# A change to a kernel

A Trainium2 kernel in raw Bass. Each change is traced through the code before it is run; then its result is given, and at the end why.

## The inputs

From the reference program:

~~~python
D_MODEL = 1024
BATCH = 1
SEQ = 128
DEPTH = 1
DEC_BATCH = 1
DEC_SEQ = 512
PAST_LEN = 128
GRID_W = 64
HEAD_DIM = 64
N_Q_HEADS = 8
N_KV_HEADS = 2
GQA_GROUP = N_Q_HEADS // N_KV_HEADS
D_ATTN = N_Q_HEADS * HEAD_DIM
D_KV = N_KV_HEADS * HEAD_DIM
RWKV_HEAD = 64
N_RWKV_HEADS = 8
D_RWKV = N_RWKV_HEADS * RWKV_HEAD
DECAY_LORA = 32
AAA_LORA = 32
GATE_LORA = 96
D_RWKV_IN = 3 * D_RWKV + 2 * DECAY_LORA + 2 * AAA_LORA + GATE_LORA
D_IN = D_ATTN + 2 * D_KV + D_RWKV_IN
D_MIX = D_ATTN + D_RWKV
RWKV_SPLITS = [D_RWKV, 2 * D_RWKV, 3 * D_RWKV, 3 * D_RWKV + 2 * DECAY_LORA, 3 * D_RWKV + 2 * DECAY_LORA + 2 * AAA_LORA]
N_GROUPS = 4
EXPERTS_PER_GROUP = 4
N_EXPERTS = N_GROUPS * EXPERTS_PER_GROUP
TOP_K_FINE = 2
D_EXPERT = 512
Q_BLOCK = 128
ROPE_THETA = 10000.0
NORM_EPS = 1e-6
GN_EPS = 64e-5
DECAY_SCALE = 0.6065306597
kernel_name = 'hymba_gqa_rwkv7_hmoe_diffusion_step'
~~~

The reference program's inputs, by name, type and shape:

~~~text
x_prompt: float32 [1, 128, 1024]
x_sample: float32 [1, 512, 1024]
cache_k: float32 [1, 1, 128, 2, 64]
cache_v: float32 [1, 1, 128, 2, 64]
state_rwkv: float32 [1, 1, 2, 8, 64, 64]
c: float32 [1, 1024]
c_ctx: float32 [1024]
w_mod: float32 [1, 1024, 6144]
b_mod: float32 [1, 6144]
norm1_g: float32 [1, 1024]
norm2_g: float32 [1, 1024]
w_in: float32 [1, 1024, 2528]
mu_shift: float32 [1, 2, 1760]
q_norm_g: float32 [1, 64]
k_norm_g: float32 [1, 64]
w0: float32 [1, 2, 512]
w_lora_up: float32 [1, 2, 32, 512]
a0: float32 [1, 2, 512]
a_lora_up: float32 [1, 2, 32, 512]
g_lora_up: float32 [1, 96, 512]
k_k: float32 [1, 512]
k_a: float32 [1, 512]
r_k: float32 [1, 8, 64]
ln_x_g: float32 [1, 512]
ln_x_b: float32 [1, 512]
w_out: float32 [1, 1024, 1024]
router_c: float32 [1, 1024, 4]
router_c_b: float32 [1, 4]
router_f: float32 [1, 1024, 16]
router_f_b: float32 [1, 16]
exp_gate: float32 [1, 16, 1024, 512]
exp_up: float32 [1, 16, 1024, 512]
exp_down: float32 [1, 16, 512, 1024]
~~~

## The kernel

This version passes the check below. Parts that the changes do not touch are left out, as marked.

~~~python
from contextlib import ExitStack
import numpy as np
import concourse.bass as bass
from concourse import mybir
F32 = mybir.dt.float32
I32 = mybir.dt.int32
ACT = mybir.ActivationFunctionType
ALU = mybir.AluOpType
AX = mybir.AxisListType
P = 128
D = 1024
KT = D // P
T_CTX, T_LAT = 128, 512
T = T_CTX + T_LAT
NTT = T // P
# ... lines 16 to 19 left out
D_QKV = D_ATTN + 2 * D_KV
PAST = 128
D_RWKV = 512
NC4 = D_RWKV // P
LORA_IN = 128
GATE_LORA = 96
NET = 14
C = 64
NCH = T // C
DS = 0.6065306597
LEVELS = 6
NG, EPG, NE = 4, 4, 16
# ... lines 32 to 34 left out
GN_EPS = 64e-5
GRID_W = 64
BIG = 3.0e38
_CONST = {}
# ... lines 39 to 45 stand in the diff
        at += n
    return at
NCONST = _const_cols()
def const_table():
    out = np.zeros((P, NCONST), np.float32)
    def put(name, value):
        a, n = _CONST[name]
        out[:, a:a + n] = np.asarray(value, np.float32).reshape(P, n)
    q = np.arange(P)
    half, pos = q // C, q % C
    put("ident", np.eye(P))
    put("istack", pos[:, None] == np.arange(C)[None])
    put("ones", np.ones((P, P)))
# ... lines 59 to 69 stand in the diff
    tt = np.arange(C)[None]
    put("mstrict", np.stack([tt > s, tt < s], 1))
    put("mincl", np.stack([tt >= s, tt <= s], 1))
    put("mnegincl", -np.stack([tt >= s, tt <= s], 1).astype(np.float32))
    hh = HD // 2
    inv = (10000.0 ** (-np.arange(0, hh, 2, dtype=np.float32) / hh)).astype(np.float32)
    tok = np.arange(T_LAT)
    rc = np.zeros((T_LAT, HD), np.float32)
    rs = np.zeros((T_LAT, HD), np.float32)
# ... lines 79 to 92 left out
class Chain:
    def __init__(self, eng, sem):
        self.eng, self.sem, self.n = eng, sem, 0
    def __call__(self, ins):
        self.n += 1
        ins.then_inc(self.sem, 1)
        self.eng.wait_ge(self.sem, self.n)
def build(nc, x_prompt, x_sample, cache_k, cache_v, state_rwkv, c, c_ctx, w_mod, b_mod, norm1_g, norm2_g, w_in,
# ... lines 101 to 104 left out
    with ctx:
        phase_sems = []
        def sem(name):
            one = nc.alloc_semaphore(name)
            phase_sems.append(one)
            return one
        top = [0]
        arena = ctx.enter_context(nc.sbuf_tensor("arena", [P, 53000], F32))
        ps = ctx.enter_context(nc.psum_tensor("ps", [P, 8, 512], F32))
        def view(at, *shape):
            n = int(np.prod(shape))
            assert at + n <= 53000, (at, n)
            v = arena[:, at:at + n]
            if len(shape) == 1:
                return v
            names = "abcdef"[:len(shape)]
            return v.rearrange("p (%s) -> p %s" % (" ".join(names), " ".join(names)), **dict(zip(names, shape)))
        def take(*shape):
            v = view(top[0], *shape)
            top[0] += int(np.prod(shape))
            return v
        const = take(NCONST)
        def cst(name, *shape):
            a, n = _CONST[name]
            v = const[:, a:a + n]
            if len(shape) < 2:
                return v
            names = "abcdef"[:len(shape)]
# ... lines 133 to 139 stand in the diff
        mu = take(2, NET)
        mu_c0 = take(NET)
        w0v, a0v = take(2, NC4), take(2, NC4)
        kkv, kav, ka1v, rkv, lngv, lnbv = (take(NC4) for _ in range(6))
# ... lines 144 to 155 left out
        CB = top[0]
        rws = view(CB, NET, T)
        qkv = view(CB + NET * T, NTT, D_QKV)
        R = CB + NET * T + NTT * D_QKV
# ... lines 160 to 163 left out
        at = R
# ... lines 165 to 177 left out
        ld_const, ld_x, ld_small, ld_ring0, ld_ring1, ld_ring2 = (
            sem(n) for n in ("ld_const", "ld_x", "ld_small", "ld_ring0", "ld_ring1", "ld_ring2"))
        ld_ring = [ld_ring0, ld_ring1, ld_ring2]
        ring_used, lora_zero, cond_ready, cond_sig = sem("ring_used"), sem("lora_zero"), sem("cond_ready"), sem("cond_sig")
        mu_ready = sem("mu_ready")
        modrow_mm, modrow_ok, bc_mm, bc_ok = sem("modrow_mm"), sem("modrow_ok"), sem("bc_mm"), sem("bc_ok")
        ld_bg = sem("ld_bg")
        ssq_ok, var_ok, std_ok, h_ok, hT_mm, hT_ok = (sem(n) for n in ("ssq_ok", "var_ok", "std_ok", "h_ok", "hT_mm", "hT_ok"))
        qkv_mm, q_ok, kv_ok, rw_mm, raw_ok, shift_ok = (sem(n) for n in ("qkv_mm", "q_ok", "kv_ok", "rw_mm", "raw_ok", "shift_ok"))
        st_cv, raw_zero = sem("st_cv"), sem("raw_zero")
        dve1, act1, pool1 = sem("dve1"), sem("act1"), sem("pool1")
# ... lines 189 to 210 left out
        with nc.Block() as block:
# ... lines 212 to 230 left out
            def _(act):
# ... lines 232 to 252 left out
                for j in range(4):
                    for cc in range(2):
                        act.wait_ge(bc_mm, n + 1)
                        dst = (shift1 if j < 2 else gain1)[:, cc, 512 * (j % 2):512 * (j % 2 + 1)]
# ... lines 257 to 280 left out
            def _(dve):
# ... lines 282 to 284 left out
                for z in range(2):
                    for m, lo, hi in ((P, 0, NET - 1), (GATE_LORA, NET - 1, NET)):
                        ins = dve.tensor_tensor(mu_c0[0:m, lo:hi], mu_c0[0:m, lo:hi], mu[0:m, z, lo:hi], ALU.subtract)
# ... lines 288 to 318 left out
                for e in range(NET):
                    m = P if e < NET - 1 else GATE_LORA
                    dve.wait_ge(raw_ok, e + 1)
                    r_, o = raw[0:m, e % 2, :], rws[0:m, e, :]
                    for k, off in ((0, 0), (1, 2)):
                        for (a, b), base in (((0, T_CTX), 0), ((T_CTX, T), T_CTX + 1)):
                            ins = dve.scalar_tensor_tensor(o[:, a:b], r_[:, base + off:base + off + b - a],
# ... lines 326 to 389 left out
        at = R
# ... lines 391 to 409 left out
        with nc.Block() as block:
# ... lines 411 to 425 left out
            def _(dve):
# ... lines 427 to 432 left out
                for tt in range(NTT):
# ... lines 434 to 452 left out
                    for k in range(4):
                        ins = dve.tensor_tensor(o4[:, :, k, :], x4[:, :, k ^ 1, :],
# ... lines 455 to 476 left out
            def _(act):
# ... lines 478 to 488 left out
                for n, (tt, h) in enumerate(units + [(0, 0)]):
# ... lines 490 to 497 left out
                    if n >= 1:
# ... lines 499 to 503 left out
                        act.activation(probT[:, m % 2, 0:wm],
                                       ps[:, 4:6, :].rearrange("p b n -> p (b n)")[:, 0:wm], ACT.Copy).then_inc(pt_ok, 1)
                for tt in range(NTT):
                    act.wait_ge(aT_mm, tt + 1)
                    act.activation(attnT[:, :, tt * P:(tt + 1) * P], ps[:, tt % 2, :].rearrange("p (j t) -> p j t", t=P),
                                   ACT.Copy).then_inc(aT_ok, 1)
# ... lines 510 to 573 left out
        chm = view(R, 2, 4, NC4, T)
        bonus = view(R + 8 * NC4 * T, NC4, T)
        at = R + 9 * NC4 * T
        t_cs, t_csm, t_e, t_em, t_ei, t_kd, t_b, t_x, t_rk = (view(at + i * T, T) for i in range(9)); at += 9 * T
# ... lines 578 to 583 stand in the diff
             "lact_ok", "wl_mm", "sig_ok", "kk_ok", "ksq_ok", "n_mm", "n_ok", "nstd_ok", "rk_ok", "bo_mm", "bo_ok",
             "cs_ok", "csm_ok", "exps_ok", "ops_done", "st_bo", "dve3", "act3"))
        def two_banks(b, m=P):
# ... lines 587 to 589 left out
        with nc.Block() as block:
# ... lines 591 to 596 left out
            def _(pe):
                pe.wait_ge(lact_ok, 1)
                n = 0
                for c4 in range(NC4):
                    for j in range(4):
                        if n >= 2:
                            pe.wait_ge(sig_ok, n - 1)
                        for hf in range(2):
                            mm = pe.matmul(ps[:, 2 * (n % 2) + hf, 0:T // 2], lorabd[:, j, c4 * P:(c4 + 1) * P],
# ... lines 606 to 611 stand in the diff
                        pe.wait_ge(n_ok, c4)
                    for hf in range(2):
                        mm = pe.matmul(ps[:, 4 + hf, 0:T // 2], blockones, ksq[:, c4, hf * T // 2:(hf + 1) * T // 2], start=True, stop=True)
                    mm.then_inc(n_mm, 1)
                    pe.wait_ge(rk_ok, c4 + 1)
# ... lines 617 to 622 left out
            def _(act):
# ... lines 624 to 627 left out
                for c4 in range(NC4):
                    for j in range(4):
                        act.wait_ge(wl_mm, n + 1)
                        dst = chm[:, j % 2, B_ if j < 2 else K_, c4, :]
# ... lines 632 to 637 stand in the diff
                for c4 in range(NC4):
                    for z in (1, 0):
                        act.wait_ge(csm_ok, n + 1)
                        act.activation(t_e, t_cs, ACT.Exp, scale=-DS)
                        act.activation(t_em, t_csm, ACT.Exp, scale=-DS)
                        act.activation(t_ei, t_cs, ACT.Exp, scale=DS)
                        last = C - 1 if z == 0 else 0
                        act.activation(pc_all[:, z, c4, :], t_cs.rearrange("p (c t) -> p c t", t=C)[:, :, last],
                                       ACT.Exp, scale=-DS).then_inc(exps_ok, 1)
                        n += 1
            @block.vector
            def _(dve):
                ch = Chain(dve, dve3)
                for c4 in range(NC4):
# ... lines 652 to 656 left out
                    dve.scalar_tensor_tensor(t_rk, rws[:, c4, :], rkv[:, c4:c4 + 1], rws[:, 4 + c4, :], ALU.mult, ALU.mult).then_inc(rk_ok, 1)
# ... lines 658 to 660 left out
                    dve.tensor_tensor(halves(bonus[:, c4, :]), two_banks(6), halves(rws[:, 8 + c4, :]), ALU.mult).then_inc(bo_ok, 1)
# ... lines 662 to 664 left out
                dve.wait_ge(sig_ok, 4 * NC4)
                n = 0
                for c4 in range(NC4):
                    kk, r_, k_ = chm[:, 0, A_, c4, :], rws[:, c4, :], rws[:, 4 + c4, :]
                    for z in (1, 0):
# ... lines 670 to 685 left out
                        dve.tensor_tensor(chm[:, z, B_, c4, :], t_b, t_ei, ALU.mult)
                        dve.tensor_tensor(chm[:, z, K_, c4, :], t_kd, t_ei, ALU.mult)
                        dve.tensor_tensor(chm[:, z, R_, c4, :], r_, t_e, ALU.mult)
                        ch(dve.tensor_tensor(chm[:, z, A_, c4, :], kk, t_em, ALU.mult))
                        n += 1
        with nc.Block() as block:
# ... lines 692 to 737 stand in the diff
            f = t0 // C
            return eng.snap((i + f) * size), eng.snap((i * -1 + (f + n - 1)) * size)
# ... lines 740 to 746 stand in the diff
                sp.wait_ge(so_ok, 1)
                for z in range(2):
                    for p in range(2):
                        sp.dma_start(new_state[0, 0, z].rearrange("(j p) v k -> p v j k", p=2)[p], rows(stage_out[:, z], p)).then_inc(st_state, 16)
# ... lines 751 to 940 stand in the diff
                        dve.wait_ge(si_mm, 1)
                        dve.tensor_copy(S, ps[:, 6:8, 0:NC4 * C].rearrange("p z (j n) -> p z j n", j=NC4)).then_inc(si_ok, 1)
                    with dve.Fori(0, n) as i:
# ... lines 944 to 983 stand in the diff
        catT = view(CB, 2 * NC4, T)
        h2T = catT
# ... lines 986 to 1011 stand in the diff
        mxc, m2c, gsum, m1f, m2f, e2 = (small_view(NTT) for _ in range(6))
        eqc, ghot, expc, lsel, eq1, hot1, l2, hot2 = (small_view(NTT, 4) for _ in range(8))
        prod = small_view(NTT, NE)
# ... lines 1015 to 1019 left out
        (ld_ring20, ld_ring21, ld_ring22, ld_in5, ld_rows5, used2, mr_mm, mr_ok, mb_mm, mb_ok, gm_ok, gsq_ok, gv_ok,
         gs_ok, yn_ok, yT_mm, g_mm, cat_ok, mix_mm, x2_ok, ss_ok, v2_ok, sd2_ok, h2_ok, h2T_mm, h2T_ok, lg_mm, lgs_ok,
         ec_ok, ex_ok, d2_ok, e2_ok, m_ok, rank_mm, slot_ok, scattered, dve5, act5) = (sem(n) for n in (
# ... lines 1023 to 1028 left out
        with nc.Block() as block:
            @block.sync
            def _(sp):
                for n, src in enumerate(chunk2):
                    if n >= 3:
                        sp.wait_ge(used2, n - 2)
                    sp.dma_start(ring2[:, n % 3], src.rearrange("(k p) n -> p k n", p=P)).then_inc(ld_ring2[n % 3], 16)
# ... lines 1036 to 1046 left out
            def _(act):
# ... lines 1048 to 1058 left out
                act.activation(yn, yacc, ACT.Square).then_inc(gsq_ok, 1)
# ... lines 1060 to 1062 left out
                for j in range(8):
                    for cc in range(2):
                        act.wait_ge(mb_mm, n + 1)
                        act.activation(mods2[j // 2][:, cc, 512 * (j % 2):512 * (j % 2 + 1)], ps[:, 6 + n % 2, :], ACT.Copy).then_inc(mb_ok, 1)
                        n += 1
                ch = Chain(act, act5)
                for tt in range(NTT):
                    act.wait_ge(x2_ok, tt + 1)
                    ins = act.activation(ps[:, 4:6, :], xs2[:, tt, :].rearrange("p (b n) -> p b n", b=2), ACT.Square, accum_out=ssq[:, tt:tt + 1])
                    ins.then_inc(ss_ok, 1)
# ... lines 1073 to 1075 left out
                for tt in range(NTT):
                    act.wait_ge(h2T_mm, tt + 1)
                    b = 2 * (tt % 2)
                    act.activation(h2T[:, :, tt * P:(tt + 1) * P],
                                   ps[:, b:b + 2, :].rearrange("p b (k t) -> p (b k) t", t=P), ACT.Copy).then_inc(h2T_ok, 1)
# ... lines 1081 to 1159 left out
            def _(dve):
# ... lines 1161 to 1163 left out
                ya = yacc.rearrange("p a b c -> p (a b) c")
# ... lines 1165 to 1232 left out
                for g in range(NG):
                    ins = dve.tensor_tensor(p4[:, :, g, :], logits[:, :, NG + 4 * g:NG + 4 * g + 4],
# ... lines 1235 to 1246 left out
                for E_, hot in ((E1, hot1), (E2, hot2)):
                    for g in range(NG):
                        ins = dve.tensor_tensor(E_[:, :, 4 * g:4 * g + 4], hot, ghot[:, :, g:g + 1].to_broadcast([P, NTT, 4]), ALU.mult)
# ... lines 1250 to 1269 left out
        at = CB
# ... lines 1271 to 1412 left out
        with nc.Block() as block:
# ... lines 1414 to 1431 left out
            def _(sp):
                for tt in range(NTT):
                    sp.wait_ge(y7, tt + 1)
                    dst = y_prompt[0] if tt == 0 else y_sample[0, (tt - 1) * P:tt * P, :]
# ... lines 1436 to 1460 left out
~~~

## The check

Each version is built for the chip and then run in the instruction-level simulator with its race detector on. The run must end, and the outputs must be finite and agree with the reference within bounds. A version can fail by a data race, a semaphore race, a deadlock, NaN or inf, wrong values, a read of memory that it has not written, or a refusal by the build. The simulator fills memory that was never written with NaN and refuses most reads of bytes that still belong to an earlier tile. The race detector takes semaphore waits and drains, with what follows from them, as order. Queue order serves between TensorE's matmuls and transposes, except in the row-tile case below; on another engine it does not order a compute instruction's write after an earlier compute instruction's read, whatever the distance. It also counts as data races, when nothing orders them, two engines on one PSUM bank and 32-partition quadrant, reads included; two matmuls from different row tiles of one tiling mode into one bank and quadrant; and two Pool instructions in which different Q7 cores both read or both write the same 16 partitions, the cores being counted from each operand's start partition. A wait on an engine's compute instruction covers its earlier compute instructions. Most reads of SBUF or PSUM bytes last written under another tensor's name are refused, padding included.

## Change 1, to the kernel above

~~~diff
--- before.py
+++ after.py
@@ -39,7 +39,7 @@
 def _const_cols():
     at = 0
     for name, n in (("ident", P), ("istack", C), ("ones", P), ("blockones", P), ("stricttri", P),
-                    ("levels", 2 * LEVELS * P), ("mstrict", 2 * C), ("mincl", 2 * C), ("mnegincl", 2 * C),
+                    ("levels", 2 * LEVELS * C), ("mstrict", 2 * C), ("mincl", 2 * C), ("mnegincl", 2 * C),
                     ("rope_c", 4 * HD), ("rope_s", 4 * HD), ("scanmask", T), ("sel", 2 * P),
                     ("prio", 4), ("tile_iota", NT)):
         _CONST[name] = (at, n)
@@ -59,11 +59,11 @@
     same = half[:, None] == half[None]
     put("blockones", same)
     put("stricttri", q[:, None] < q[None])
-    s, t = pos[:, None], pos[None]
-    lev = np.zeros((P, 2, LEVELS, P))
+    s, t = pos[:, None], np.arange(C)[None]
+    lev = np.zeros((P, 2, LEVELS, C))
     for j in range(LEVELS):
         m = 2 ** j
-        near = same & (s // (2 * m) == t // (2 * m)) & (s // m != t // m)
+        near = (s // (2 * m) == t // (2 * m)) & (s // m != t // m)
         lev[:, 0, j] = -1.0 * (near & (t > s))
         lev[:, 1, j] = -1.0 * (near & (t < s))
     put("levels", lev)
@@ -133,7 +133,7 @@
             return v.rearrange("p (%s) -> p %s" % (" ".join(names), " ".join(names)), **dict(zip(names, shape)))
         ident, istack, ones, blockones = cst("ident"), cst("istack"), cst("ones"), cst("blockones")
         stricttri = cst("stricttri")
-        levels = cst("levels", 2, LEVELS, P)
+        levels = cst("levels", 2, LEVELS, C)
         mstrict, mincl, mnegincl = cst("mstrict", 2, C), cst("mincl", 2, C), cst("mnegincl", 2, C)
         rope_c, rope_s = cst("rope_c", 4, HD), cst("rope_s", 4, HD)
         scanmask, sel = cst("scanmask"), cst("sel", 2, P)
@@ -578,6 +578,8 @@
         ksq = view(at, NC4, T)
         assert at + NC4 * T <= 53000, at
         A_, R_, B_, K_ = range(4)
+        vt = view(CB + NET * T, NCH, NC4, C)
+        vt_mm, vt_ok = sem("vt_mm"), sem("vt_ok")
         lora_in, gate_in = rws[:, 12, :], rws[:, 13, :]
         (lact_ok, wl_mm, sig_ok, kk_ok, ksq_ok, n_mm, n_ok, nstd_ok, rk_ok, bo_mm, bo_ok, cs_ok, csm_ok, exps_ok,
          ops_done, st_bo, dve3, act3) = (sem(n) for n in (
@@ -606,6 +608,17 @@
                                            lora_in[:, hf * T // 2:(hf + 1) * T // 2], start=True, stop=True)
                         mm.then_inc(wl_mm, 1)
                         n += 1
+                for ch_i in range(NCH):
+                    b = 2 * (ch_i % 2)
+                    if ch_i >= 2:
+                        pe.wait_ge(vt_ok, ch_i - 1)
+                    else:
+                        pe.wait_ge(sig_ok, 4 * NC4)
+                    for j in range(NC4):
+                        for p in range(2):
+                            r_ = slice(64 * p, 64 * p + 64)
+                            mm = pe.matmul(ps[r_, b, j * C:(j + 1) * C], rws[r_, 8 + j, ch_i * C:(ch_i + 1) * C], istack[r_, :], start=True, stop=True)
+                    mm.then_inc(vt_mm, 1)
                 for c4 in range(NC4):
                     pe.wait_ge(ksq_ok, c4 + 1)
                     if c4 >= 1:
@@ -632,6 +645,9 @@
                         bias = (w0v if j < 2 else a0v)[:, j % 2, c4:c4 + 1]
                         act.activation(halves(dst), two_banks(2 * (n % 2)), ACT.Sigmoid, bias=bias).then_inc(sig_ok, 1)
                         n += 1
+                for ch_i in range(NCH):
+                    act.wait_ge(vt_mm, ch_i + 1)
+                    act.activation(vt[:, ch_i], ps[:, 2 * (ch_i % 2), 0:NC4 * C].rearrange("p (j n) -> p j n", j=NC4), ACT.Copy).then_inc(vt_ok, 1)
                 act.wait_ge(n_ok, NC4)
                 act.activation(ksq, ksq, ACT.Sqrt).then_inc(nstd_ok, 1)
                 n = 0
@@ -692,46 +708,50 @@
             @block.gpsimd
             def _(pool):
                 nc.clear_and_free_semaphores(phase_sems)
-        BDC = NC4 * P
-        bdin = view(CB, 2, 5, NC4, P)
-        at = CB + NET * T
-        yacc = view(at, NCH, NC4, C); at += NCH * NC4 * C
+        at = CB
+        bdin = view(at, 2, 2, NC4, P); at += 4 * NC4 * P
+        ari = view(at, 2, NC4, 3, C); at += 6 * NC4 * C
+        ars = view(at, 2, 2, NC4, C); at += 4 * NC4 * C
+        assert at <= CB + 8 * T
+        at = CB + NET * T + NCH * NC4 * C
         S = view(at, 2, NC4, C); at += 2 * NC4 * C
         Vc = view(at, 2, NC4, C); at += 2 * NC4 * C
         assert at <= R
         at = R + 8 * NC4 * T
-        LTb = view(at, 2, NC4, P); at += 2 * BDC
-        Lm = view(at, 2, 2, NC4, P)
-        stage_in = view(at, 2, NC4, C)
-        stage_out = view(at + 512, 2, NC4, C)
-        at += 4 * BDC
-        bdout0 = at
-        MTb, RKb, RBb, Ktb, Btb = (view(at + i * 2 * BDC, 2, NC4, P) for i in range(5)); at += 10 * BDC
-        Zb, XTb = view(at, 2, NC4, P), view(at + 2 * BDC, 2, NC4, P); at += 4 * BDC
-        bdout1 = at
-        Xc, XTc, Zc = (view(at + i * 2 * NC4 * C, 2, NC4, C) for i in range(3)); at += 6 * NC4 * C
-        RHc, Uc = Zc, XTc
+        HC = 2 * NC4 * C
+        LTc = view(at, 2, NC4, C); at += HC
+        Lm = view(at, 2, 2, NC4, C); at += 2 * HC
+        MTc, RKc, RBc, Ktc, Btc, Xc, XTc, Zc, Uc, stage_in, stage_out = (view(at + i * HC, 2, NC4, C) for i in range(11))
+        at += 11 * HC
+        yacc = view(at, NCH, NC4, C); at += NCH * NC4 * C
+        RHc = Zc
         assert at <= 53000, at
         N_CTX = T_CTX // C
         spans = ((0, N_CTX, 0), (T_CTX, T_LAT // C, N_CTX))
+        LV = LEVELS - 1
         def sems(*names):
             return [[sem(f"{n}_{d}") for d in ("fwd", "bwd")] for n in names]
-        (bdg, bds, lm_ok, gB, gK, gT, w_mm, xt_mm, xq_mm, rhs_mm, u_mm, y_mm, sn_mm, lt_ok, rb_ok, rk_ok, tr_ok, z_ok,
-         xt_ok, xc_ok, rh_ok, uc_ok, y_ok, s_add, s_ok) = sems(
-            "bd_bkv", "bd_ar", "lm_ok", "gram_b", "gram_k", "gram_t", "w_mm", "xt_mm", "xq_mm", "rhs_mm", "u_mm",
-            "y_mm", "sn_mm", "lt_ok", "rb_ok", "rk_ok", "tr_ok", "z_ok", "xt_ok", "xc_ok", "rh_ok", "uc_ok", "y_ok",
-            "s_add", "s_ok")
+        (bdg, bds, lm_ok, xt1_ok, gB, gK, lg_mm4, w_mm, xt_mm, xq_mm, rhs_mm, u_mm, y_mm, sn_mm, lt_ok, rb_ok, rk_ok,
+         vc_ok, x1_tmp, x1_ok, z_ok, xt_ok, xc_ok, rh_ok, uc_ok, y_ok, s_add, s_ok) = sems(
+            "bd_bk", "ar_seq", "lm_ok", "xt1_ok", "gram_b", "gram_k", "gram_l", "w_mm", "xt_mm", "xq_mm", "rhs_mm", "u_mm",
+            "y_mm", "sn_mm", "lt_ok", "rb_ok", "rk_ok", "vc_ok", "x1_tmp", "x1_ok", "z_ok", "xt_ok", "xc_ok", "rh_ok",
+            "uc_ok", "y_ok", "s_add", "s_ok")
         zero4, half_ok, ld_state, st_state, so_mm, si_mm, so_ok, si_ok = (sem(n) for n in (
             "zero4", "half_ok", "ld_state", "st_state", "state_out_mm", "state_in_mm", "state_out_ok", "state_in_ok"))
-        GB, GK, GT, GV = 0, 1, 2, 3
+        GB, GK = 0, 2
+        W4, X4 = 4, 6
         def start_counts(eng, *pairs):
             for pair in pairs:
                 for one in pair:
                     eng.nop().then_inc(one, 1)
-        def quarter(bank, first=0):
-            return ps[:, bank, first:first + NC4 * C].rearrange("p (j n) -> p j n", j=NC4)
-        def diag(v, p):
-            return v[64 * p:64 * p + 64, :, 64 * p:64 * p + 64]
+        def settle(eng):
+            eng.wait_ge(zero4, 4)
+        def quarter(bank):
+            return ps[:, bank, 0:NC4 * C].rearrange("p (j n) -> p j n", j=NC4)
+        def gram(bank, k):
+            return ps[:, bank:bank + 2, 0:6 * C].rearrange("p b (j n) -> p b j n", j=2)[:, :, :, k * C:(k + 1) * C]
+        def by2(v):
+            return v.rearrange("p (b j) n -> p b j n", b=2)
         def rows(v, p):
             return v[64 * p:64 * p + 64]
         def chunks(eng, i, t0, n, size=C):
@@ -740,7 +760,6 @@
         with nc.Block() as block:
             @block.sync
             def _(sp):
-                sp.wait_ge(so_mm, 1)
                 for z in range(2):
                     for p in range(2):
                         sp.dma_start(rows(stage_in[:, z], p), state_rwkv[0, 0, z].rearrange("(j p) v k -> p v j k", p=2)[p]).then_inc(ld_state, 16)
@@ -751,190 +770,156 @@
                 sp.wait_ge(st_state, 64)
             @block.gpsimd
             def _(pool):
-                pool.memset(view(CB, 10 * BDC), 0.0).then_inc(zero4, 1)
-                pool.memset(LTb, 0.0).then_inc(zero4, 1)
-                pool.memset(view(bdout0, bdout1 - bdout0), 0.0).then_inc(zero4, 1)
+                pool.memset(bdin, 0.0).then_inc(zero4, 1)
+                pool.tensor_copy(ari[:, :, :, 2, :].rearrange("p z j n -> p (z j) n"), istack.unsqueeze(1).to_broadcast([P, 2 * NC4, C])).then_inc(zero4, 1)
                 pool.memset(S, 0.0).then_inc(zero4, 1)
                 pool.memset(yacc, 0.0).then_inc(zero4, 1)
-                pool.wait_ge(zero4, 5)
-                start_counts(pool, bdg, bds, lm_ok)
+                pool.wait_ge(zero4, 4)
+                start_counts(pool, bdg, bds, lm_ok, xt1_ok)
                 for t0, n, s0 in spans:
-                    if t0:
-                        pool.wait_ge(st_state, 64)
-                        pool.wait_ge(si_mm, 1)
                     with pool.Fori(0, n) as i:
                         s = i + s0
                         tok = chunks(pool, i, t0, n)
                         for z in range(2):
-                            pool.wait_ge(gT[z], s + 1)
+                            pool.wait_ge(gK[z], s + 1)
+                            pool.wait_ge(lg_mm4[z], s + 1)
                             for p in range(2):
+                                settle(pool)
                                 r_ = slice(64 * p, 64 * p + 64)
-                                pool.tensor_copy(bdin[r_, z, 2:4, :, 64 * p:64 * p + 64].rearrange("p a j t -> p (a j) t"),
-                                                 chm[r_, z, 2:4, :, bass.ds(tok[z], C)].rearrange("p a j t -> p (a j) t"))
-                                ins = pool.tensor_copy(diag(bdin[:, z, 4], p), rws[r_, 8:12, bass.ds(tok[z], C)])
-                                if p == 0:
-                                    ins.then_inc(half_ok, 1)
-                                    pool.wait_ge(half_ok, s * 4 + z + 1)
+                                ins = pool.tensor_copy(bdin[r_, z, :, :, 64 * p:64 * p + 64].rearrange("p a j t -> p (a j) t"),
+                                                       chm[r_, z, 2:4, :, bass.ds(tok[z], C)].rearrange("p a j t -> p (a j) t"))
+                                ins.then_inc(half_ok, 1)
+                                pool.wait_ge(half_ok, s * 4 + 2 * z + p + 1)
+                            settle(pool)
+                            for a in range(2):
+                                ins = pool.tensor_copy(ari[:, z, :, a, :], chm[:, z, a, :, bass.ds(tok[z], C)])
                             ins.then_inc(bdg[z], 1)
-                            pool.wait_ge(bdg[z], s + 2)
-                        def level(z, j):
+                        def level(z, l):
                             pool.wait_ge(lt_ok[z], s + 2)
-                            pool.wait_ge(w_mm[z], s * LEVELS + max(j - 1, 0) + 1)
-                            pool.tensor_tensor(Lm[:, z, j % 2], LTb[:, z], levels[:, z, j].unsqueeze(1).to_broadcast([P, NC4, P]),
+                            pool.wait_ge(w_mm[z], s * LV + max(l - 3, 0) + 1)
+                            pool.tensor_tensor(Lm[:, z, l % 2], LTc[:, z], levels[:, z, l].unsqueeze(1).to_broadcast([P, NC4, C]),
                                                ALU.mult).then_inc(lm_ok[z], 1)
-                        for j in range(2):
+                        for z in range(2):
+                            pool.wait_ge(lt_ok[z], s + 2)
+                            pool.tensor_tensor(XTc[:, z], LTc[:, z], levels[:, z, 0].unsqueeze(1).to_broadcast([P, NC4, C]), ALU.mult).then_inc(xt1_ok[z], 1)
+                            level(z, 1)
+                            pool.wait_ge(xt1_ok[z], s * 2 + 2)
+                            pool.tensor_tensor(XTc[:, z], XTc[:, z], istack.unsqueeze(1).to_broadcast([P, NC4, C]), ALU.add).then_inc(xt1_ok[z], 1)
+                        for l in range(2, LEVELS):
                             for z in range(2):
-                                level(z, j)
-                        pool.wait_ge(lm_ok[1], s * LEVELS + 2 + 1)
-                        for z in range(2):
-                            pool.wait_ge(y_mm[z], s + 1)
-                            for p in range(2):
-                                r_ = slice(64 * p, 64 * p + 64)
-                                ins = pool.tensor_copy(bdin[r_, z, 0:2, :, 64 * p:64 * p + 64].rearrange("p a j t -> p (a j) t"),
-                                                       chm[r_, z, 0:2, :, bass.ds(tok[z], C)].rearrange("p a j t -> p (a j) t"))
-                                if p == 0:
-                                    ins.then_inc(half_ok, 1)
-                                    pool.wait_ge(half_ok, s * 4 + z + 3)
-                            ins.then_inc(bds[z], 1)
-                            pool.wait_ge(bds[z], s + 2)
-                        for j in range(2, LEVELS):
-                            for z in range(2):
-                                level(z, j)
+                                level(z, l)
+                                if l == 2:
+                                    pool.wait_ge(y_mm[z], s + 1)
+                                    settle(pool)
+                                    pool.tensor_copy(ars[:, z].rearrange("p a j t -> p (a j) t"),
+                                                     chm[:, z, 0:2, :, bass.ds(tok[z], C)].rearrange("p a j t -> p (a j) t")).then_inc(bds[z], 1)
             @block.tensor
             def _(pe):
-                pe.wait_ge(zero4, 5)
-                start_counts(pe, gB, gK, gT, w_mm, xt_mm, xq_mm, rhs_mm, u_mm, y_mm, sn_mm)
+                pe.wait_ge(zero4, 4)
+                start_counts(pe, gB, gK, lg_mm4, w_mm, xt_mm, xq_mm, rhs_mm, u_mm, y_mm, sn_mm)
+                def product(bank, z, terms):
+                    settle(pe)
+                    for j in range(NC4):
+                        for k, (lhs, rhs) in enumerate(terms):
+                            for p in range(2):
+                                r_ = rhs if rhs is istack else rhs[:, j]
+                                mm = pe.matmul(ps[64 * p:64 * p + 64, bank + z, j * C:(j + 1) * C], rows(lhs[:, j], p), rows(r_, p),
+                                               start=(k == 0), stop=(k == len(terms) - 1))
+                    return mm
                 for t0, n, s0 in spans:
                     if t0:
                         for z in range(2):
                             pe.wait_ge(s_ok[z], s0 + 1)
-                            for p in range(2):
-                                for j in range(NC4):
-                                    mm = pe.matmul(ps[64 * p:64 * p + 64, 4 + z, j * C:(j + 1) * C], rows(S[:, z, j], p), rows(istack, p), start=True, stop=True)
+                            mm = product(W4, z, [(S[:, z], istack)])
                         mm.then_inc(so_mm, 1)
                         pe.wait_ge(ld_state, 64)
                         pe.wait_ge(y_ok[0], s0 + 1)
                         pe.wait_ge(y_ok[1], s0 + 1)
                         for z in range(2):
-                            for p in range(2):
-                                for j in range(NC4):
-                                    mm = pe.matmul(ps[64 * p:64 * p + 64, 6 + z, j * C:(j + 1) * C], rows(stage_in[:, z, j], p), rows(istack, p), start=True, stop=True)
+                            mm = product(X4, z, [(stage_in[:, z], istack)])
                         mm.then_inc(si_mm, 1)
                         pe.wait_ge(so_ok, 1)
                         pe.wait_ge(si_ok, 1)
                     with pe.Fori(0, n) as i:
                         s = i + s0
-                        tok = chunks(pe, i, t0, n)
                         for z in range(2):
                             prev = s if z == 0 else s + 1
                             pe.wait_ge(bdg[z], s + 2)
-                            ar = [chm[:, z, 0:2, j, bass.ds(tok[z], C)] for j in range(NC4)]
                             pe.wait_ge(rb_ok[1 - z], prev + 1)
+                            for bank, a, free, done in ((GB, 0, rb_ok, gB), (GK, 1, rk_ok, gK)):
+                                pe.wait_ge(free[1 - z], prev + 1)
+                                for j in range(NC4):
+                                    mm = pe.matmul(ps[:, bank + j // 2, (j % 2) * 3 * C:(j % 2 + 1) * 3 * C], bdin[:, z, a, j],
+                                                   ari[:, z, j].rearrange("p a n -> p (a n)"), start=True, stop=True)
+                                mm.then_inc(done[z], 1)
+                            pe.wait_ge(s_ok[z], s + 1)
+                            settle(pe)
                             for j in range(NC4):
-                                mm = pe.matmul(ps[:, GB, j * P:(j + 1) * P], bdin[:, z, B_, j], ar[j], start=True, stop=True)
-                            mm.then_inc(gB[z], 1)
-                            pe.wait_ge(rk_ok[1 - z], prev + 1)
-                            for j in range(NC4):
-                                mm = pe.matmul(ps[:, GK, j * P:(j + 1) * P], bdin[:, z, K_, j], ar[j], start=True, stop=True)
-                            mm.then_inc(gK[z], 1)
-                            pe.wait_ge(tr_ok[1 - z], prev + 1)
-                            for j in range(NC4):
-                                pe.matmul(ps[:, GT, j * C:(j + 1) * C], bdin[:, z, K_, j], istack, start=True, stop=True)
-                            for j in range(NC4):
-                                pe.matmul(ps[:, GT, 256 + j * C:256 + (j + 1) * C], bdin[:, z, B_, j], istack, start=True, stop=True)
-                            for j in range(NC4):
-                                mm = pe.matmul(ps[:, GV, j * C:(j + 1) * C], bdin[:, z, 4, j], istack, start=True, stop=True)
-                            mm.then_inc(gT[z], 1)
-                        for l in range(LEVELS):
+                                for p in range(2):
+                                    mm = pe.matmul(ps[64 * p:64 * p + 64, W4 + z, j * C:(j + 1) * C], rows(ari[:, z, j, 0], p),
+                                                   rows(bdin[:, z, 0, j], p)[:, 64 * p:64 * p + 64], start=True, stop=True)
+                            mm.then_inc(lg_mm4[z], 1)
+                        for l in range(1, LEVELS):
                             for z in range(2):
-                                pe.wait_ge(lm_ok[z], s * LEVELS + l + 2)
-                                if l == 0:
-                                    pe.wait_ge(s_ok[z], s + 1)
+                                pe.wait_ge(lm_ok[z], s * LV + l + 1)
+                                if l == 1:
+                                    pe.wait_ge(x1_ok[z], s + 2)
                                 else:
-                                    pe.wait_ge(xt_ok[z], s * LEVELS + l + 1)
-                                if l >= 2:
-                                    pe.wait_ge(xc_ok[z], s * 4 + (l - 1) + 1)
-                                for j in range(NC4):
-                                    mm = pe.matmul(ps[:, 4 + z, j * C:(j + 1) * C], Lm[:, z, l % 2, j],
-                                                   istack if l == 0 else Xc[:, z, j], start=True, stop=True)
-                                mm.then_inc(w_mm[z], 1)
+                                    pe.wait_ge(xt_ok[z], s * LV + l)
+                                    pe.wait_ge(xc_ok[z], s * (LV - 1) + l)
+                                product(W4, z, [(Lm[:, z, l % 2], Xc[:, z])]).then_inc(w_mm[z], 1)
                             for z in range(2):
-                                pe.wait_ge(z_ok[z], s * LEVELS + l + 2)
-                                if 1 <= l < LEVELS - 1:
-                                    if l == 1:
-                                        pe.wait_ge(y_ok[z], s + 1)
-                                    for j in range(NC4):
-                                        mm = pe.matmul(ps[:, 6 + z, j * C:(j + 1) * C], XTb[:, z, j], Zc[:, z, j], start=True, stop=True)
-                                    mm.then_inc(xq_mm[z], 1)
-                                for j in range(NC4):
-                                    mm = pe.matmul(ps[:, 4 + z, j * C:(j + 1) * C], Zb[:, z, j],
-                                                   istack if l == 0 else XTc[:, z, j], start=True, stop=True)
-                                mm.then_inc(xt_mm[z], 1)
+                                pe.wait_ge(z_ok[z], s * LV + l + 1)
+                                if l == 1:
+                                    pe.wait_ge(xt1_ok[z], s * 2 + 3)
+                                    pe.wait_ge(y_ok[z], s + 1)
+                                if l < LEVELS - 1:
+                                    product(X4, z, [(XTc[:, z], Zc[:, z])]).then_inc(xq_mm[z], 1)
+                                product(W4, z, [(Zc[:, z], XTc[:, z])]).then_inc(xt_mm[z], 1)
                         for z in range(2):
                             pe.wait_ge(bds[z], s + 2)
                             pe.wait_ge(rk_ok[z], s + 2)
-                            pe.wait_ge(tr_ok[z], s + 2)
-                            pe.wait_ge(xc_ok[z], s * 4 + 4 + 1)
-                            for j in range(NC4):
-                                pe.matmul(ps[:, 6 + z, j * C:(j + 1) * C], bdin[:, z, A_, j], S[:, z, j], start=True, stop=False)
-                                mm = pe.matmul(ps[:, 6 + z, j * C:(j + 1) * C], MTb[:, z, j], Vc[:, z, j], start=False, stop=True)
-                            mm.then_inc(rhs_mm[z], 1)
+                            pe.wait_ge(vc_ok[z], s + 2)
+                            pe.wait_ge(xc_ok[z], s * (LV - 1) + LV)
+                            product(X4, z, [(ars[:, z, 0], S[:, z]), (MTc[:, z], Vc[:, z])]).then_inc(rhs_mm[z], 1)
                         for z in range(2):
                             pe.wait_ge(rh_ok[z], s + 2)
-                            pe.wait_ge(xt_ok[z], s * LEVELS + LEVELS + 1)
-                            for j in range(NC4):
-                                mm = pe.matmul(ps[:, 4 + z, j * C:(j + 1) * C], XTb[:, z, j], RHc[:, z, j], start=True, stop=True)
-                            mm.then_inc(u_mm[z], 1)
+                            pe.wait_ge(xt_ok[z], s * LV + LV + 1)
+                            product(W4, z, [(XTc[:, z], RHc[:, z])]).then_inc(u_mm[z], 1)
                         for z in range(2):
                             pe.wait_ge(uc_ok[z], s + 2)
-                            pe.wait_ge(rb_ok[z], s + 2)
-                            for j in range(NC4):
-                                out = ps[:, 6 + z, j * C:(j + 1) * C]
-                                pe.matmul(out, bdin[:, z, R_, j], S[:, z, j], start=True, stop=False)
-                                pe.matmul(out, RKb[:, z, j], Vc[:, z, j], start=False, stop=False)
-                                mm = pe.matmul(out, RBb[:, z, j], Uc[:, z, j], start=False, stop=True)
-                            mm.then_inc(y_mm[z], 1)
-                            for j in range(NC4):
-                                out = ps[:, 4 + z, j * C:(j + 1) * C]
-                                pe.matmul(out, Ktb[:, z, j], Vc[:, z, j], start=True, stop=False)
-                                mm = pe.matmul(out, Btb[:, z, j], Uc[:, z, j], start=False, stop=True)
-                            mm.then_inc(sn_mm[z], 1)
+                            product(X4, z, [(ars[:, z, 1], S[:, z]), (RKc[:, z], Vc[:, z]), (RBc[:, z], Uc[:, z])]).then_inc(y_mm[z], 1)
+                            product(W4, z, [(Ktc[:, z], Vc[:, z]), (Btc[:, z], Uc[:, z])]).then_inc(sn_mm[z], 1)
             @block.scalar
             def _(act):
-                act.wait_ge(zero4, 5)
-                start_counts(act, tr_ok, xt_ok, uc_ok)
+                act.wait_ge(zero4, 4)
+                start_counts(act, vc_ok, xt_ok, uc_ok)
                 for t0, n, s0 in spans:
                     if t0:
                         act.wait_ge(so_mm, 1)
                         act.activation(stage_out, ps[:, 4:6, 0:NC4 * C].rearrange("p z (j n) -> p z j n", j=NC4), ACT.Copy).then_inc(so_ok, 1)
                     with act.Fori(0, n) as i:
                         s = i + s0
+                        chunk = chunks(act, i, t0, n, 1)
                         for z in range(2):
-                            act.wait_ge(gT[z], s + 2)
-                            for p in range(2):
-                                act.activation(diag(Ktb[:, z], p), rows(quarter(GT), p), ACT.Copy)
-                                act.activation(diag(Btb[:, z], p), rows(quarter(GT, 256), p), ACT.Copy, scale=-1.0)
-                            act.activation(Vc[:, z], quarter(GV), ACT.Copy).then_inc(tr_ok[z], 1)
-                        for l in range(LEVELS):
+                            act.wait_ge(sn_mm[z], s + 1)
+                            act.activation(Vc[:, z], vt[:, bass.ds(chunk[z], 1)].squeeze(1), ACT.Copy).then_inc(vc_ok[z], 1)
+                        for l in range(1, LEVELS):
                             for z in range(2):
-                                act.wait_ge(xt_mm[z], s * LEVELS + l + 2)
-                                if l < LEVELS - 1:
-                                    act.activation(XTc[:, z], quarter(4 + z), ACT.Copy)
-                                act.activation(diag(XTb[:, z], 0), rows(quarter(4 + z), 0), ACT.Copy)
-                                act.activation(diag(XTb[:, z], 1), rows(quarter(4 + z), 1), ACT.Copy).then_inc(xt_ok[z], 1)
+                                act.wait_ge(xt_mm[z], s * LV + l + 1)
+                                act.activation(XTc[:, z], quarter(W4 + z), ACT.Copy).then_inc(xt_ok[z], 1)
                         for z in range(2):
                             act.wait_ge(u_mm[z], s + 2)
-                            act.activation(Uc[:, z], quarter(4 + z), ACT.Copy).then_inc(uc_ok[z], 1)
+                            act.activation(Uc[:, z], quarter(W4 + z), ACT.Copy).then_inc(uc_ok[z], 1)
             @block.vector
             def _(dve):
-                dve.wait_ge(zero4, 5)
-                start_counts(dve, lt_ok, rb_ok, rk_ok, z_ok, xc_ok, rh_ok, y_ok, s_add, s_ok)
-                def eye(v, p=None):
-                    m = istack if p is None else rows(istack, p)
-                    return m.unsqueeze(1).to_broadcast([P if p is None else 64, NC4, C])
+                dve.wait_ge(zero4, 4)
+                start_counts(dve, lt_ok, rb_ok, rk_ok, x1_tmp, x1_ok, z_ok, xc_ok, rh_ok, y_ok, s_add, s_ok)
+                eye = istack.unsqueeze(1).to_broadcast([P, NC4, C])
                 def masked(dst, src, m):
-                    for p in range(2):
-                        ins = dve.tensor_tensor(diag(dst, p), rows(src, p), rows(m, p).unsqueeze(1).to_broadcast([64, NC4, C]), ALU.mult)
+                    mb = m.unsqueeze(1).to_broadcast([P, 2, C])
+                    for b in range(2):
+                        ins = dve.tensor_tensor(by2(dst)[:, b], src[:, b], mb, ALU.mult)
                     return ins
                 for t0, n, s0 in spans:
                     if t0:
@@ -944,40 +929,38 @@
                         s = i + s0
                         chunk = chunks(dve, i, t0, n, 1)
                         for z in range(2):
-                            g1 = ps[:, GB, :].rearrange("p (j a t) -> p j a t", a=2, t=C)
-                            g2 = ps[:, GK, :].rearrange("p (j a t) -> p j a t", a=2, t=C)
                             dve.wait_ge(gB[z], s + 2)
-                            dve.wait_ge(lm_ok[z], s * LEVELS + 1)
-                            for p in range(2):
-                                ins = dve.tensor_copy(diag(LTb[:, z], p), rows(g1[:, :, 0], p))
-                            ins.then_inc(lt_ok[z], 1)
-                            masked(RBb[:, z], g1[:, :, 1], mnegincl[:, z]).then_inc(rb_ok[z], 1)
+                            dve.wait_ge(lm_ok[z], s * LV + 1)
+                            dve.tensor_copy(by2(LTc[:, z]), gram(GB, 0)).then_inc(lt_ok[z], 1)
+                            masked(RBc[:, z], gram(GB, 1), mnegincl[:, z])
+                            dve.tensor_scalar(by2(Btc[:, z]), gram(GB, 2), -1.0, None, ALU.mult).then_inc(rb_ok[z], 1)
                             dve.wait_ge(gK[z], s + 2)
-                            masked(MTb[:, z], g2[:, :, 0], mstrict[:, z])
-                            masked(RKb[:, z], g2[:, :, 1], mincl[:, z]).then_inc(rk_ok[z], 1)
-                        for l in range(LEVELS):
+                            masked(MTc[:, z], gram(GK, 0), mstrict[:, z])
+                            masked(RKc[:, z], gram(GK, 1), mincl[:, z])
+                            dve.tensor_copy(by2(Ktc[:, z]), gram(GK, 2)).then_inc(rk_ok[z], 1)
+                            dve.wait_ge(lg_mm4[z], s + 2)
+                            dve.tensor_tensor(Xc[:, z], quarter(W4 + z), levels[:, 1 - z, 0].unsqueeze(1).to_broadcast([P, NC4, C]), ALU.mult).then_inc(x1_tmp[z], 1)
+                            dve.wait_ge(x1_tmp[z], s + 2)
+                            dve.tensor_tensor(Xc[:, z], Xc[:, z], eye, ALU.add).then_inc(x1_ok[z], 1)
+                        for l in range(1, LEVELS):
                             for z in range(2):
-                                dve.wait_ge(w_mm[z], s * LEVELS + l + 2)
-                                if l < LEVELS - 1:
-                                    dve.tensor_tensor((Xc if l == 0 else Zc)[:, z], quarter(4 + z), eye(0), ALU.add)
-                                for p in range(2):
-                                    ins = dve.tensor_tensor(diag(Zb[:, z], p), rows(quarter(4 + z), p), eye(0, p), ALU.add)
-                                ins.then_inc(z_ok[z], 1)
-                            if 1 <= l < LEVELS - 1:
+                                dve.wait_ge(w_mm[z], s * LV + l + 1)
+                                dve.tensor_tensor(Zc[:, z], quarter(W4 + z), eye, ALU.add).then_inc(z_ok[z], 1)
+                            if l < LEVELS - 1:
                                 for z in range(2):
-                                    dve.wait_ge(xq_mm[z], s * 4 + l + 1)
-                                    dve.tensor_copy(Xc[:, z], quarter(6 + z)).then_inc(xc_ok[z], 1)
+                                    dve.wait_ge(xq_mm[z], s * (LV - 1) + l + 1)
+                                    dve.tensor_copy(Xc[:, z], quarter(X4 + z)).then_inc(xc_ok[z], 1)
                         for z in range(2):
                             dve.wait_ge(rhs_mm[z], s + 2)
-                            dve.tensor_copy(RHc[:, z], quarter(6 + z)).then_inc(rh_ok[z], 1)
+                            dve.tensor_copy(RHc[:, z], quarter(X4 + z)).then_inc(rh_ok[z], 1)
                         for z in range(2):
                             dve.wait_ge(y_mm[z], s + 2)
                             dve.wait_ge(y_ok[z], s + 1)
-                            dve.wait_ge(y_ok[1 - z], (s if z == 0 else s + 1) + 1)
+                            dve.wait_ge(y_ok[1 - z], s + 1 + z)
                             ya = yacc[:, bass.ds(chunk[z], 1)].squeeze(1)
-                            dve.tensor_tensor(ya, ya, quarter(6 + z), ALU.add).then_inc(y_ok[z], 1)
+                            dve.tensor_tensor(ya, ya, quarter(X4 + z), ALU.add).then_inc(y_ok[z], 1)
                             dve.wait_ge(sn_mm[z], s + 2)
-                            dve.tensor_tensor(S[:, z], S[:, z], quarter(4 + z), ALU.add).then_inc(s_add[z], 1)
+                            dve.tensor_tensor(S[:, z], S[:, z], quarter(W4 + z), ALU.add).then_inc(s_add[z], 1)
                             dve.wait_ge(s_add[z], s + 2)
                             pc_ = pc_all[:, z, :, bass.ds(chunk[z], 1)].to_broadcast([P, NC4, C])
                             dve.tensor_tensor(S[:, z], S[:, z], pc_, ALU.mult).then_inc(s_ok[z], 1)
@@ -986,26 +969,24 @@
         bmodA, g2row = view(CB + 8 * T, 4, 512), view(CB + 8 * T + 2048, D)
         assert 8 * T + 2048 + D <= 13 * T
         bmodB = lorabd
-        modrow2 = view(CB + NET * T + NCH * NC4 * C, 2, 512)
+        modrow2 = view(CB + NET * T + 2 * D, 2, 512)
         at = R
         bonus2 = view(at, NC4, T)
         yn = view(at + NC4 * T, NCH, NC4, C)
         h2 = view(at, NTT, D); at += NTT * D
         ring2 = view(at, 3, KT, 512); at += 3 * KT * 512
         gate1, shift2, gain2 = (view(at + i * 2 * D, 2, D) for i in range(3)); at += 6 * D
-        tmp5 = view(at, 2, D)
-        at5 = at + 2 * D
         XS = 53000 - NTT * D
         xs2 = view(XS, NTT, D)
         gate2 = view(XS - 2 * D, 2, D)
-        assert at + NTT * 0 <= XS - 2 * D, (at, XS)
+        assert at <= XS - 2 * D, (at, XS)
         tmp5 = view(CB + NET * T, 2, D)
         free0 = _CONST["levels"][0] + 0
         lv = [free0]
         def small_view(*shape):
             v = view(lv[0], *shape)
             lv[0] += int(np.prod(shape))
-            assert lv[0] <= free0 + 2 * LEVELS * P
+            assert lv[0] <= _CONST["scanmask"][0]
             return v
         gmean, gvar = small_view(NCH * NC4), small_view(NCH * NC4)
         logits = small_view(NTT, NG + NE)
~~~

### Trace

1. Hunks in order.
 - `levels` table: width P to C, `same` dropped from `near`.
 - Phase 3: view `vt`, semaphores `vt_mm`/`vt_ok`; PE transposes into banks 0 and 2, ACT copies.
 - Phase 4 layout: `bdin` halved, `ari`, `ars`, compact operands of [2,4,64], `yacc` moved past R, new semaphores, `LV = 5`.
 - sync: `so_mm` wait dropped before the state loads.
 - gpsimd: copies into `bdin`, `ari`, `ars`; `XTc` level 0; `level(z, l)` for l = 1..5.
 - PE: `product`, grams in banks 0-3, W4 = banks 4-5, X4 = banks 6-7.
 - ACT: `Vc` from `vt`, `XTc`, `Uc`. DVE: masks, `Xc`, `Zc`, `S`, `yacc`.
 - Phase 5: `modrow2` moved, asserts changed.

2. Table. `levels` has 2*6*64 = 768 columns; `near` is built from `pos[:, None]` against `np.arange(C)[None]`, so it is [128, 64] and fills `lev` of (128, 2, 6, 64). `same` only masked the off-diagonal halves, which no longer exist. Small views now stop at `scanmask`, from a base at `levels`: 768+384+512 = 1664 columns, more than the old 1536. This closes.

3. `vt`. Chunks 0 and 1 wait `sig_ok` 16, so the sigmoid reads of banks 0-3 are done. Chunk 2 waits `vt_ok` 1, chunk 9 waits `vt_ok` 8, which is the previous user of its bank. ACT waits `vt_mm` ch_i+1. Row tile p writes partitions 64p to 64p+63, so the row tiles use different quadrants. `vt` has 10*4*64 = 2560 words at CB+8960, the old `qkv` space; phase 4 starts after it. Closed on the printed lines.

4. Phase 4 space. `bdin` 2048 + `ari` 1536 + `ars` 1024 = 4608, under 5120. `S` and `Vc` end at CB+8960+2560+1024 = CB+12544, under R = CB+12800. After `chm` (20480): 512+1024+11*512+2560 = 9728, so the end is R+30208, below the old R+32256. It fits.

5. Does dropping `so_mm` expose `stage_in`? It is now its own view, not an alias of `Lm`, and nothing else writes it. `stage_out` is also separate. Closed.

6. Pool copies. `bdin` halves wait `half_ok` at s*4+2z+p+1: values 1, 2, 3, 4 at s=0, and 37..40 at s=9. `gK` and `lg_mm4` at s+1 cover the previous readers of `bdin` and `ari`, since both start at 1. `ari` slot 2 is never rewritten. `ars` waits `y_mm` s+1, which covers its last reader in the previous trip. These hold.

7. PE grams. Each matmul writes 192 columns, two per bank, 384 of 512. GB covers banks 0-1, GK banks 2-3. z=0 waits `rb_ok[1]` s+1 and z=1 waits `rb_ok[0]` s+2, so the one bank pair is drained between directions. The `lg_mm4` product waits `s_ok` s+1, after DVE has read bank 4+z for the previous `S`. Closed.

8. `Lm` slots. `Lm[:, z, l % 2]` gives level 1 slot 1, level 2 slot 0, level 3 slot 1, level 4 slot 0, level 5 slot 1. Pool must not write level l before PE has finished level l-2. The guard is `pool.wait_ge(w_mm[z], s * LV + max(l - 3, 0) + 1)`. What value does PE give? `start_counts` makes `w_mm` 1; each trip adds 5, one per level. After level l of trip s it is 5s+1+l. DVE agrees, waiting `s * LV + l + 1` for that product.
 - s=0: level 1 finished means 2. Level 3 waits only 0+0+1 = 1, the starting count.
 - s=0: level 4 needs level 2, value 3, and waits 2. Level 5 needs level 3, value 4, and waits 3.
 - s=4: level 3 needs 22 and waits 21, the value left by trip 3. s=9: needs 47, waits 46.
 So each reuse inside a trip is guarded one increment short.

9. Can another wait order level 3 after PE's level 1 read? Between Pool's level 1 and level 3 stand `lt_ok[z]` s+2 (DVE, before the levels), `xt1_ok[z]` s*2+2 (Pool itself), `y_mm[z]` s+1 (previous trip) and `settle` on `zero4` 4 (set-up). None follows from the current `w_mm`. PE's level 1 read additionally waits `x1_ok` s+2, which needs `lg_mm4`, two DVE instructions and a semaphore trip. In the other direction PE waits `lm_ok[z]` s*5+2, a lower bound that holds nothing back. Pool's `tensor_tensor` into slot 1 and PE's `product(W4, z, [(Lm[:, z, 1], Xc[:, z])])` are therefore unordered. The Trainium skill's overview says the engines run in parallel and synchronize only through semaphores.

10. Levels 2 and 1: level 2 waits 5s+1, covering the previous level 4 in slot 0. Level 1 waits 5s+1, covering the previous level 5. Only the reuse inside a trip fails.

11. Other operands. `XTc` level 0 on Pool follows `lt_ok`, whose `gB` comes after the previous `u_mm` in PE order. `Zc` at level l follows `w_mm` of l, which PE issues after `xt_mm` of l-1. `Vc` waits `sn_mm` s+1. Inside a trip `S` changes only after `sn_mm` s+2. All closed.

12. Phase 5. `yacc` now lies at R+27648 to R+30208. The old bound R+32256 ≤ 53000 with R lowered by 768 gives R ≤ 19976. The printed constants (3140 plus `tile_iota`), the small takes and a persistent `lorabd` of 2048 put R near 18150 or higher, if `lorabd` is a take. `yacc` would then run from about 45800 past 48350, over `gate2` (45832-47880) and the start of `xs2` (47880). The ACT copies into `mods2` wait only `mb_mm`. The takes and the `xs2` load are among the left-out lines, so this remains a second suspicion, of the same kind.

13. Weighing. The build bounds hold on the printed sums, and no wait exceeds its producer's count, so no hang is seen. The `Lm` reuse in step 8 occurs from trip 0 with no covering order, and a detector based on ordering should report it whatever values result. Corrupted level masks could also give wrong values, but the unordered write against PE's read is met first. The forecast is a data race between Pool and TensorE on `Lm`.

Verdict before the run: it fails with a data race (chance of passing: 4 in 100).

### Result

The version failed with a data race.

~~~text
RaceCondition: Single-core race (core 0)
WRITE(arena) without proper synchronization with prior op READ(arena) which is PE instruction #999, but this WRITE is only synchronized with PE instructions through #986.
Prior Instruction I-3169 :  PE Matmult wait:S[zero4]>=4 out=[dt.float32@ps_set+2048:[[4096, 64], [1, 64]]] in=[dt.float32@arena_set+43617:[[53000, 64], [1, 64]], dt.float32@arena_set+40289:[[53000, 64], [1, 64]]] start_tensor_calc=True stop_tensor_calc=True tile_size=(64, 64) tile_position=(0, 0) 
Current Instruction I-2907 :  PL TensorTensor wait:S[w_mm_fwd]>=R[Pool_tmp_2876] out=[dt.float32@arena_set+40289:[[53000, 128], [1, 256]]] in=[dt.float32@arena_set+39521:[[53000, 128], [1, 256]], dt.float32@arena_set+768:[[53000, 128], [0, 4], [1, 64]]] op=AluOpType.mult  update:S[lm_ok_fwd]++1
~~~

## Trying a fix

Step 8 found it. The message's Pool multiply into 40289 is level 3 of `Lm[:, 0, 1]`; its wait on `w_mm_fwd` misses PE instruction #999, the level 1 product reading 40289. The slot guard needs `l - 2` in place of `l - 3`.

~~~diff
--- before.py
+++ after.py
@@ -797,5 +797,5 @@
                         def level(z, l):
                             pool.wait_ge(lt_ok[z], s + 2)
-                            pool.wait_ge(w_mm[z], s * LV + max(l - 3, 0) + 1)
+                            pool.wait_ge(w_mm[z], s * LV + max(l - 2, 0) + 1)
                             pool.tensor_tensor(Lm[:, z, l % 2], LTc[:, z], levels[:, z, l].unsqueeze(1).to_broadcast([P, NC4, C]),
                                                ALU.mult).then_inc(lm_ok[z], 1)
~~~

Levels 3, 4 and 5 now wait for 5s+2, 5s+3 and 5s+4, the counts after the products of levels 1, 2 and 3. Those products need only earlier masks, so no cycle appears. The remaining risk is step 12: the message puts `LTc` at 39521, hence `yacc` at 46689 to 49249, over part of `gate2` and `xs2`. The phase 5 waits that may order these are left out, so a second race is possible. Chance of passing: 74 in 100.

The patched version failed with a data race.

~~~text
RaceCondition: Single-core race (core 0)
WRITE(arena) without proper synchronization with prior op READ(arena) which is DVE instruction #881, but this WRITE is only synchronized with DVE instructions through #880. The current op is SDMA packets on HWDGE queue of Activation (qActDynamicHW) engines 0,1,2,3,4,5,6,7,8,9,10,11,12,13,14,15 (#45 on engine 0).
Prior Instruction I-5283 : DVE TensorReduce out=[dt.float32@arena_set+576:[[53000, 128], [1, 40]]] in=[dt.float32@arena_set+46689:[[53000, 128], [64, 40], [1, 64]]] op=AluOpType.add axis=AxisListType.X  update:S[dve5]++1
Current Instruction I-4786 : ACT DMACopy out=[dt.float32@arena_set+47880:[[53000, 128], [1, 1024]]] in=[dt.float32@in_x_prompt_dram_set:[[1024, 128], [1, 1024]]] queue=qActDynamicHW mode=Copy oob_is_err=True cce_op=AluOpType.bypass single_packet=False ant_dge_precooked=True  update:S[ld_in5]+=16
~~~

### A second try, on top of the first

The `Lm` race is gone; one it hid now shows. DVE #881, a TensorReduce over the 2560 words at 46689, reads `yacc`. The Activation DMA of `x_prompt` writes 1024 words at 47880, the first tile of `xs2` (53000 - 5*1024), ordered only through #880. The second race puts R at 46689 - 27648 = 19041, so `yacc` covers 46689 to 49249, also crossing `gate2` at 45832 to 47880. The change set this off by moving `yacc` behind the eleven operands; step 12 suspected it. `yacc` needs words that phase 5 leaves alone while it is read. After `gain2` ends at R+23552 = 42593, 3239 words lie free before `gate2`. Placing `yacc` there cures both overlaps; a wait would need left-out lines. `MTc`, `RKc`, `RBc` fill R+22016 to R+23552 exactly, so `yacc` follows them.

~~~diff
--- before.py
+++ after.py
@@ -722,7 +722,10 @@
         LTc = view(at, 2, NC4, C); at += HC
         Lm = view(at, 2, 2, NC4, C); at += 2 * HC
-        MTc, RKc, RBc, Ktc, Btc, Xc, XTc, Zc, Uc, stage_in, stage_out = (view(at + i * HC, 2, NC4, C) for i in range(11))
-        at += 11 * HC
+        MTc, RKc, RBc = (view(at + i * HC, 2, NC4, C) for i in range(3))
+        at += 3 * HC
         yacc = view(at, NCH, NC4, C); at += NCH * NC4 * C
+        assert R + 8 * NC4 * T + 3 * D <= at - NCH * NC4 * C and at <= 53000 - NTT * D - 2 * D
+        Ktc, Btc, Xc, XTc, Zc, Uc, stage_in, stage_out = (view(at + i * HC, 2, NC4, C) for i in range(8))
+        at += 8 * HC
         RHc = Zc
         assert at <= 53000, at
~~~

`yacc` becomes 42593 to 45153, clear of `gain2` below and `gate2` and `xs2` above. The phase 4 total stays R+30208 = 49249, and no two of its views overlap, so its waits are unaffected. The new `assert` needs R+23552 <= 42593 and 45153 <= 45832; both hold. The risk is a left-out phase 5 view placed in this gap or an unseen fault later; the printed layout shows neither. Chance of passing: 88 in 100.

The patched version passed the check.

The pass confirms both edits together; the patched version was not run on a chip. The deeper `w_mm` wait and the new place of `yacc` cure the two faults, and no part of the change is given up. "no two of its views overlap" is false: `RHc = Zc` stays an alias, and its waits are unchanged. The added `assert` guards the placement; it orders nothing. The move was not run without the new wait.

## Why change 1 failed

The deciding rule is the check's: a write on one engine or DMA queue must be ordered after another's earlier read of the same words, by semaphore waits or drains and what follows from them. The old kernel had one for the slots, since it counted levels from 0, six per trip, and `max(j - 1, 0)` waited 6s+j, exactly the count after level j-2.

The second fault falls under the same rule, between phases' buffers: `yacc` outlives its block, so phase 5 may load or write other data into its words only where that write is ordered after the last read of `yacc`. The old kernel kept it at `CB + NET * T`, below R, away from `gate2` and `xs2`. Between `yacc` and those two buffers, disjoint words need no order.

The Trainium skill's architecture page calls unsynchronized access by parallel engines a real hazard, so a chip can also lose the level 1 mask. The load of x can likewise replace words of `yacc` before they are summed.

The trace in hindsight. Steps 8 and 9 decided the first race. Step 1 is wrong in one detail: `bdin` is not halved, it goes from five blocks per direction to two, 5120 words to 2048. Step 4 has the right size, and nothing rests on the slip. Step 12 rested on left-out takes and gave only a lower estimate of R, about 900 words under the real one; its suspicion of `xs2` was right: the first try's run met that race. The overlap with `gate2` is real by the addresses, yet no run reported a race there. The patched version removes both.

To carry over. When a change renumbers the steps of a double-buffered loop and moves its first step out, recompute the semaphore count that means "slot's last reader finished" for each reuse, with the starting count included. When it moves a buffer that outlives its phase, compare the new range with every other buffer that the next phase writes, and where they meet, find the order that puts the write after the last read.
